# A change to a kernel

A Trainium2 kernel in raw Bass. Each change is traced through the code before it is run; then its result is given, and at the end why.

## The inputs

From the reference program:

~~~python
D_MODEL = 1024
BATCH = 1
SEQ = 512
DEPTH = 1
CHUNK = 64
N_MEM = 256
A_HEADS = 8
A_HEAD_DIM = 64
A_WIDTH = A_HEADS * A_HEAD_DIM
DECAY_LORA = 64
AAA_LORA = 64
GATE_LORA = 128
LNX_EPS = 64e-5
B_BLOCKS = 8
B_WIDTH = 512
B_BLOCK_DIM = B_WIDTH // B_BLOCKS
B_CONV = 4
LRU_C = 8.0
X_HEADS = 4
X_HEAD_DIM = D_MODEL // X_HEADS
D_FF = 2816
FFN_CONV = 3
NORM_EPS = 1e-6
RWKV_COLS = 3 * A_WIDTH + DECAY_LORA + AAA_LORA + GATE_LORA
P_IN = RWKV_COLS + 2 * B_WIDTH + 2 * D_MODEL
DEPTH_2 = 2
DEEPNORM_ALPHA = (2 * DEPTH_2) ** 0.25
DEEPNORM_BETA = (8 * DEPTH_2) ** -0.25
LN_EPS = 1e-5
RMS_EPS = 1e-6
NUM_BUCKETS = 32
REL_MAX_DIST = 2048
REL_HEADS = 4
GDN_HEADS = 6
GDN_DK = 128
GDN_DV = 128
GDN_CONV = 4
GDN_CHUNK = 64
GDN_QK = GDN_HEADS * GDN_DK
GDN_V = GDN_HEADS * GDN_DV
SWA_CONFIGS = ((128, 1), (512, 4), (2048, 16))
SWA_GROUPS = len(SWA_CONFIGS)
SWA_HEADS = 4
SWA_HEAD_DIM = 64
SWA_BLOCK = 128
SWA_QKV = SWA_GROUPS * SWA_HEADS * SWA_HEAD_DIM
DIFF_HEADS = 4
def setup_inputs(seed=0):
    out = dict(first_inputs(seed))
    for name, value in second_inputs(seed + 1).items():
        if name != "x":
            out[name + "_2"] = value
    return out
def setup_inputs(seed=0):
    import zlib
    import numpy as np
    out = dict(_drawn_inputs(seed))
    spreads = {}
    factors = {'k_k': 8.0,
     'k_a': 2.711,
     'lnx_g': 3.281,
     'lnx_b': 8.0,
     'conv_b_b': 3.028,
     'b_rg_a': 8.0,
     'b_rg_x': 8.0,
     'norm_x_g': 8.0,
     'norm_mem_g': 6.599,
     'ffn_conv_b': 4.787,
     'rel_bias_2': 4.539,
     'gdn_norm_w_2': 5.49,
     'diff_lambda_2': 8.0,
     'diff_norm_w_2': 6.988,
     'gla_w_gate_2': 3.25,
     'gla_b_gate_2': 8.0,
     'gla_norm_w_2': 7.445,
     'ffn_conv_b_2': 6.484}
    for name, (base, spread) in spreads.items():
        noise = np.random.default_rng([zlib.crc32(name.encode()), seed]).standard_normal(out[name].shape)
        drawn = base * np.exp(spread * noise) if base else spread * noise
        out[name] = jnp.asarray(drawn.astype(out[name].dtype))
    for name, factor in factors.items():
        out[name] = (out[name] * factor).astype(out[name].dtype)
    return out
~~~

## The kernel

This version passes the check below. Parts that the changes do not touch are left out, as marked.

~~~python
from contextlib import ExitStack, contextmanager
import math
import numpy as np
import concourse.bass as bass
from concourse import mybir
F32 = mybir.dt.float32
F32R = mybir.dt.float32r
ALU = mybir.AluOpType
ACT = mybir.ActivationFunctionType
AX_X = mybir.AxisListType.X
P = 128
S, D = 512, 1024
NT, ND = S // P, D // P
# ... lines 14 to 51 left out
    at = np.cumsum([0] + [len(x) for x in parts])
    which = np.concatenate(parts)
    pad = -len(which) % 512
    which = np.concatenate([which, np.full(pad, 32)])
# ... lines 56 to 87 left out
    def at(self, name, kb, *shape, dtype=F32):
        STAGES[0] += 1
        return self.nc.alloc_sbuf_tensor_at(f"{name}_{STAGES[0]}", list(shape), dtype,
                                            offset=self.base + int(kb * 1024))
# ... lines 92 to 97 left out
class Weights:
# ... lines 99 to 106 left out
        self.source, self.order, self.after, self.unit, self.groups = [], {}, {}, {}, {}
# ... lines 108 to 134 left out
        self.after[name, n] = len(self.source)
# ... lines 136 to 143 left out
        self.after[name, g] = len(self.source)
# ... lines 145 to 173 left out
    def split_low(self, eng, end, on=None):
        while self.lows < min(len(self.source), end):
# ... lines 176 to 178 left out
            (on or self.nc.vector).tensor_tensor(self.low[c % SPLIT][:, 0:w], self.raw[c % RAW][:, 0:w],
                                                 self.high[c % SPLIT][:, 0:w].bitcast(F32),
                                                 ALU.subtract).then_inc(self.low_done, 1)
# ... lines 182 to 227 left out
    def sums_rows(self, pe, PS, name, g, tokens, high, low, after=None):
# ... lines 229 to 248 left out
class Fold:
    def __init__(self, nc, R, prefix, x, gain, high, low, sq, acc, rstd, var):
        self.nc, self.x, self.gain, self.high, self.low = nc, x, gain, high, low
        self.S = {n: R[prefix + n] for n in FOLD}
        self.sq, self.acc, self.rstd, self.var = sq, acc, rstd, var
    def act(self, act, k):
        self.nc.scalar.activation(self.high[:, k, :], self.x[:, k, :], ACT.Copy,
                                  scale=self.gain[:, k:k + 1]).then_inc(self.S["high_ok"], 1)
        if k >= 2:
            act.wait_ge(self.S["acc_ok"], k - 1)
        self.nc.scalar.activation(self.sq[k % 2][:], self.x[:, k, :], ACT.Square).then_inc(self.S["sq_ok"], 1)
    def dve(self, dve, k):
        dve.wait_ge(self.S["high_ok"], k + 1)
        self.nc.vector.scalar_tensor_tensor(self.low[:, k, :], self.x[:, k, :], self.gain[:, k:k + 1],
                                            self.high[:, k, :].bitcast(F32), ALU.mult,
                                            ALU.subtract).then_inc(self.S["low_ok"], 1)
    def pool(self, pool, k):
        pool.wait_ge(self.S["sq_ok"], k + 1)
# ... lines 267 to 272 left out
    def pe(self, pe, C):
        pe.wait_ge(self.S["acc_ok"], ND - 1)
        self.nc.tensor.matmul(self.var, C["over_d"][:], self.acc[:], start=True, stop=False)
        pe.wait_ge(self.S["sq_ok"], ND)
        self.nc.tensor.matmul(self.var, C["over_d"][:], self.sq[(ND - 1) % 2][:], start=False,
                              stop=True).then_inc(self.S["var_ok"], 1)
    def act_rstd(self, act, C):
        act.wait_ge(self.S["var_ok"], 1)
        self.nc.scalar.activation(self.rstd[:], self.var, ACT.Ln, bias=C["rms_eps"][:, 0:1]).then_inc(
            self.S["rstd_ok"], 1)
        act.wait_ge(self.S["rstd_ok"], 1)
        self.nc.scalar.activation(self.rstd[:], self.rstd[:], ACT.Exp, scale=-0.5).then_inc(self.S["rstd_ok"], 1)
FOLD = ("high_ok", "low_ok", "sq_ok", "acc_ok", "var_ok", "rstd_ok")
class LayerNorm:
    def __init__(self, nc, R, prefix, x, ready, gain, minus_gain, bias, high, low, arena, PS):
        self.nc, self.x, self.ready, self.gain, self.bias, self.high, self.low = nc, x, ready, gain, bias, high, low
        self.S = {n: R[prefix + n] for n in LN}
        self.minus_gain = minus_gain
# ... lines 291 to 307 stand in the diff
        self.nc.scalar.activation(self.sq[k % 2][:], self.x[:, k, :], ACT.Square).then_inc(self.S["sq_ok"], 1)
    def pool_half(self, pool):
        for k in range(2):
            self.ready(pool, k)
        self.nc.gpsimd.tensor_tensor(self.half[:], self.x[:, 0, :], self.x[:, 1, :], ALU.add).then_inc(
            self.S["half_ok"], 1)
        for k in (2, 3):
            self.ready(pool, k)
            pool.wait_ge(self.S["half_ok"], k - 1)
            self.nc.gpsimd.tensor_tensor(self.half[:], self.half[:], self.x[:, k, :], ALU.add).then_inc(
                self.S["half_ok"], 1)
    def pool(self, pool, k):
        gp = self.nc.gpsimd
        pool.wait_ge(self.S["zc_ok"], k + 1)
        if k == 0:
            gp.tensor_copy(self.sum[:], self.x[:, 0, :]).then_inc(self.S["sum_ok"], 1)
            pool.wait_ge(self.S["sq_ok"], 1)
            gp.tensor_copy(self.squares[:], self.sq[0][:]).then_inc(self.S["squares_ok"], 1)
        else:
            pool.wait_ge(self.S["sum_ok"], k)
            gp.tensor_tensor(self.sum[:], self.sum[:], self.x[:, k, :], ALU.add).then_inc(self.S["sum_ok"], 1)
            pool.wait_ge(self.S["sq_ok"], k + 1)
            pool.wait_ge(self.S["squares_ok"], k)
            gp.tensor_tensor(self.squares[:], self.squares[:], self.sq[k % 2][:], ALU.add).then_inc(
                self.S["squares_ok"], 1)
    def pe_centre(self, pe, C):
        pe.wait_ge(self.S["half_ok"], 3)
        self.nc.tensor.matmul(self.centre, C["over_half"][:], self.half[:], start=True, stop=True).then_inc(
            self.S["centre_ok"], 1)
# ... lines 337 to 347 stand in the diff
    def act_stats(self, act, C):
        act.wait_ge(self.S["e1_ok"], 1)
        self.nc.scalar.activation(self.mean2[:], self.e1, ACT.Square).then_inc(self.S["mean2_ok"], 1)
        act.wait_ge(self.S["var_ok"], 1)
        self.nc.scalar.activation(self.rstd[:], self.mean2[:], ACT.Ln, bias=C["ln_eps"][:, 0:1]).then_inc(
# ... lines 353 to 373 stand in the diff
        self.nc.scalar.activation(self.high[:, k, :], self.x[:, k, :], ACT.Identity,
                                  bias=self.bias[:, k:k + 1]).then_inc(self.S["high_ok"], 1)
    def dve_low(self, dve, k):
        dve.wait_ge(self.S["scaled"], k + 1)
        dve.wait_ge(self.S["high_ok"], k + 1)
# ... lines 379 to 390 stand in the diff
    sems = [nc.alloc_semaphore(f"{name}_{STAGES[0]}") for name in names]
    with nc.Block(no_gpsimd_drain=True) as block:
        yield block, dict(zip(names, sems, strict=True))
    nc.clear_and_free_semaphores(sems)
    nc.all_engine_barrier(sem_only=True)
def split_high(nc, act, src, high, k, done):
    nc.scalar.activation(high[:, k, :], src[:, k, :], ACT.Copy).then_inc(done, 1)
def split_low(nc, dve, src, high, low, k, high_done, done):
    dve.wait_ge(high_done, k + 1)
    nc.vector.tensor_tensor(low[:, k, :], src[:, k, :], high[:, k, :].bitcast(F32), ALU.subtract).then_inc(done, 1)
# ... lines 401 to 405 left out
def attention(nc, C, PS, items, width, values, loads=(), loaded=None):
    with stage(nc, "scores_ready", "logits_ready", "max_ready", "exp_ready", "probs_ready", "turned", "turned_sb",
               "pv_ready", "out_ready", "own") as (
            block, scores_ready, logits_ready, max_ready, exp_ready, probs_ready, turned, turned_sb, pv_ready,
            out_ready, own), Memory(nc) as mem:
# ... lines 411 to 460 left out
        def _(dve):
            steps = Steps(dve, own)
            def weigh(t):
# ... lines 464 to 468 left out
                if more:
# ... lines 470 to 473 left out
                    nc.vector.scalar_tensor_tensor(L[par][:, a:b], L[par][:, a:b], tot[:, par, 0:1], L[par][:, c:d],
                                                   ALU.mult, ALU.subtract).then_inc(probs_ready, 1)
# ... lines 476 to 546 left out
def mixer_region(nc, C, W, PS, A, E, x, constants, scratch, bias_row, rows_stored, gates, keep):
# ... lines 548 to 550 left out
    sq, acc, rstd = [E.at("sq", kb, P, S) for kb in (68, 70)], E.at("acc", 72, P, S), E.at("rstd", 74, P, S)
# ... lines 552 to 556 left out
    squares, norm = [E.at("k_square", kb, P, S) for kb in (82, 84)], [E.at("k_norm", kb, P, S) for kb in (86, 88)]
    scaled, gate = E.at("scaled", 98, P, S), [E.at("gate", kb, P, S) for kb in (90, 92, 94, 96)]
# ... lines 559 to 567 left out
    with region(nc, "gain", *(f"x{k}" for k in range(ND)), "constants", "filled", "raw_read", "conved", "gates", "ga",
                "tanh", "decay", "den", "twice", "root", "u", "ux", "one", "scan", "yb", "mixed", "wide", "lora", "gated",
                "kn", "squared", "head_sums", "k_norm", "kn_done", "own", "rest", "score", "rows", "row_out", "tables", *(f"out{b}" for b in range(4)),
                "lam_act", "lam_dve", *FOLD) as (block, R):
        fold = Fold(nc, R, "", x, C["norm_mix_g"], high, low, sq, acc, rstd, PS[6][:])
        @block.sync
        def _(sp):
            sp.dma_start(table[0:32, :], A["rel_bias"]).then_inc(R["tables"], 16)
            sp.dma_start(hot[:], A["one_hot"]).then_inc(R["tables"], 16)
            sp.dma_start(C["norm_mix_g"][:], A["norm_mix_g"]).then_inc(R["gain"], 16)
# ... lines 578 to 589 left out
        def _(pe):
# ... lines 591 to 596 left out
            W.sums(pe, PS, "mix_in", W.groups["mix_in"][0], high, low, R["low_ok"])
# ... lines 598 to 600 left out
            for i in range(4, len(blocks)):
                name, n = blocks[i]
                W.sums(pe, PS, name, [(n, 0)], high, low)
                if i in (5, 7, 9, 11):
# ... lines 605 to 608 left out
                    else:
                        pe.wait_ge(R["rstd_ok"], 1)
# ... lines 611 to 623 left out
                if 21 <= i < 21 + NA:
# ... lines 625 to 630 left out
                    nc.tensor.matmul(PS[6 + j % 2][:], C["pair_ones"][:], squares[j % 2][:], start=True,
                                     stop=True).then_inc(R["head_sums"], 1)
        @block.scalar
        def _(act):
# ... lines 635 to 640 left out
            act.wait_ge(R["gain"], 16)
# ... lines 642 to 648 left out
            for i, (name, n) in enumerate(blocks):
# ... lines 650 to 654 left out
                if i < 2 * NB and i % 2 == 0:
                    nc.scalar.activation(p[:], p[:], ACT.Identity, bias=C["b_in"][:, n:n + 1]).then_inc(
# ... lines 657 to 660 left out
                elif name == "mix_in":
# ... lines 662 to 667 left out
                    nc.scalar.activation(M[:, n, :], p[:], ACT.Identity, bias=C["b_in"][:, n:n + 1],
# ... lines 669 to 712 left out
                if i in (14, 16, 18, 20):
                    j = (i - 14) // 2
                    act.wait_ge(R["lora"], j + 1)
                    if j == 0:
                        act.wait_ge(R["low_ok"], ND)
                        act.wait_ge(R["sq_ok"], ND)
# ... lines 719 to 722 left out
                if i in (19, 20, 22, 23):
# ... lines 724 to 727 left out
                    nc.scalar.activation(squares[j % 2][:], KN[:, j, :], ACT.Square).then_inc(R["squared"], 1)
                if 22 <= i < 22 + NA:
# ... lines 730 to 733 left out
                    nc.scalar.activation(norm[j % 2][:], PS[6 + j % 2][:], ACT.Sqrt).then_inc(R["k_norm"], 1)
            act.wait_ge(R["raw_read"], len(blocks))
        @block.vector
        def _(dve):
            steps = Steps(dve, R["own"])
# ... lines 739 to 743 left out
            dve.wait_ge(R["rstd_ok"], 2)
# ... lines 745 to 760 left out
            def lambdas_end():
# ... lines 762 to 764 left out
                nc.vector.tensor_tensor(lam8, lam8, col[:, 2, :], ALU.subtract).then_inc(R["lam_dve"], 1)
# ... lines 766 to 786 left out
            def unit(j):
                dve.wait_ge(R["k_norm"], j + 1)
                p = norm[j % 2]
# ... lines 790 to 792 left out
            def rest(j):
# ... lines 794 to 798 left out
                steps.one(nc.vector.tensor_scalar(scaled[:], BV[:, j, :], 1.0, C["k_a"][:, j:j + 1], ALU.subtract,
                                                  ALU.mult))
                steps(nc.vector.tensor_tensor_scan(CU[:, j, :], C["restart"][:], LD[:, j, :], 0.0, ALU.mult, ALU.add))
                steps(nc.vector.scalar_tensor_tensor(k, scaled[:], 1.0, k, ALU.add, ALU.mult))
                dve.wait_ge(R["kn_done"], j + 1)
                nc.vector.tensor_tensor(BV[:, j, :], BV[:, j, :], KN[:, j, :], ALU.mult).then_inc(R["rest"], 1)
            for i, (name, n) in enumerate(blocks):
# ... lines 806 to 812 left out
                W.freed(nc.vector.tensor_tensor(raw[i % 3][:], W.bank(PS, name, n)[:], rstd[:], ALU.mult), name, n)
# ... lines 814 to 869 left out
    _, at = one_hot_positions()
# ... lines 871 to 879 left out
def merge_region(nc, C, W, PS, A, E, x, gates, keep):
# ... lines 881 to 896 left out
    with region(nc, "mem_in", "x_in", "g_in", "a_in", "b_in", "squashed", "mean", "centred", "bonus", "valued", "y_sq",
# ... lines 898 to 900 left out
        norm = Fold(nc, R, "", x, C["norm_x_g"], x_high, x_low, x_sq, x_acc, x_rstd, PS[6][:])
# ... lines 902 to 909 left out
        def _(pe):
            def mean(j):
# ... lines 912 to 941 left out
                    nc.tensor.matmul(PS[6][:, 0:NMEM], C["over_d"][:], mem_acc[:], start=True, stop=False)
                    pe.wait_ge(R["mem_sq"], ND)
                    nc.tensor.matmul(PS[6][:, 0:NMEM], C["over_d"][:], mem_sq[(ND - 1) % 2][:], start=False,
                                     stop=True).then_inc(R["mem_var"], 1)
# ... lines 946 to 1097 left out
        def _(dve):
            steps = Steps(dve, R["own"])
            W.split_low(dve, c0 + SPLIT)
            for j in range(NA):
                dve.wait_ge(R["mean"], j + 1)
                nc.vector.tensor_tensor(Y[:, j, :], Y[:, j, :], PS[6 + j % 2][:], ALU.subtract).then_inc(
                    R["centred"], 1)
            for kk in range(ND):
                dve.wait_ge(R["mem_high"], kk + 1)
                nc.vector.scalar_tensor_tensor(mem_low[:, kk, :], mem[:, kk, :], C["norm_mem_g"][:, kk:kk + 1],
                                               mem_high[:, kk, :].bitcast(F32), ALU.mult, ALU.subtract).then_inc(
                    R["mem_low"], 1)
            def scaled(j):
# ... lines 1111 to 1119 left out
            def y_split(j):
                dve.wait_ge(R["y_high"], j + 1)
                nc.vector.tensor_tensor(y_low[:, j, :], Y[:, j, :], y_high[:, j, :].bitcast(F32),
                                        ALU.subtract).then_inc(R["y_low"], 1)
            for part in range(parts):
# ... lines 1125 to 1130 left out
                if part in (5, 6):
                    for j in (2 * part - 10, 2 * part - 9):
                        dve.wait_ge(R["yb_high"], j + 1)
                        nc.vector.tensor_tensor(b_low[:, j, :], YB[:, j, :], b_high[:, j, :].bitcast(F32),
                                                ALU.subtract).then_inc(R["yb_low"], 1)
# ... lines 1136 to 1144 left out
            for n in range(ND):
# ... lines 1146 to 1160 left out
                if n:
                    dve.wait_ge(R["m_high"], n)
                    nc.vector.tensor_tensor(low[:, n - 1, :], first[(n - 1) % 2][:], high[:, n - 1, :].bitcast(F32),
                                            ALU.subtract).then_inc(R["m_low"], 1)
# ... lines 1165 to 1168 left out
            nc.vector.tensor_tensor(low[:, ND - 1, :], first[(ND - 1) % 2][:], high[:, ND - 1, :].bitcast(F32),
                                    ALU.subtract).then_inc(R["m_low"], 1)
# ... lines 1171 to 1180 left out
            dve.wait_ge(R["rstd_ok"], 2)
# ... lines 1182 to 1198 left out
def first_recurrence_region(nc, C, PS, A, E, x, M, KN, BV, Y):
# ... lines 1200 to 1210 left out
    def at(n, g):
        return G * n + g + 1
# ... lines 1213 to 1222 left out
    with region(nc, "a_sums", "t_sums", "tt_sums", "w_ready", "t_ready", "tt_ready", "masked", "v_turned", "ab", "ak", "rk_scored",
# ... lines 1224 to 1543 left out
        def _(dve):
            def exponents(n):
# ... lines 1546 to 1551 left out
                nc.vector.tensor_tensor(X0[:], CU[:, :, t], mid, ALU.subtract).then_inc(R["sub"], 1)
                nc.vector.tensor_tensor(X5[:], CU[:, :, t], LD[:, :, t], ALU.subtract).then_inc(R["sub"], 1)
                dve.wait_ge(R["sub"], 4 * n + 2)
                nc.vector.tensor_tensor(LD[:, :, t], X0[:], LD[:, :, t], ALU.subtract).then_inc(R["sub"], 1)
                if n:
                    dve.wait_ge(R["b_turned"], n)
                nc.vector.tensor_tensor(X3[:], last, CU[:, :, t], ALU.subtract).then_inc(R["sub"], 1)
# ... lines 1559 to 1612 left out
            def rhs(n):
# ... lines 1614 to 1618 left out
                nc.vector.tensor_tensor(R_[:], RI[n % 2][:], PS[6][:], ALU.subtract).then_inc(R["r"], 1)
# ... lines 1620 to 1651 left out
            nc.vector.tensor_tensor(C["gd_low"][:], w_gd[:], C["gd_high"][:].bitcast(F32), ALU.subtract).then_inc(
                R["filled"], 1)
            nc.vector.tensor_tensor(C["ba_low"][:], w_ba[:], C["ba_high"][:].bitcast(F32), ALU.subtract).then_inc(
                R["filled"], 1)
            dve.wait_ge(R["lam_exp"], 1)
            nc.vector.tensor_tensor(C["lam"][:], e[:, 0:1], e[:, 1:2], ALU.subtract).then_inc(R["lam"], 1)
# ... lines 1658 to 1741 left out
def recurrence_region(nc, C, PS, E, QKVZ, BETA, GAM, O, keep):
# ... lines 1743 to 1756 left out
    def at(n, g):
        return G * n + g + 1
# ... lines 1759 to 1762 left out
    with region(nc, "a_sums", "t_sums", "tt_sums", "spread", "betas", "kk", "kq", "k_turned", "v_turned", "t_turned",
# ... lines 1764 to 1946 left out
        def _(act):
# ... lines 1948 to 2061 left out
            nc.scalar.activation(sums[:, :, done], sums[:, :, done], ACT.Exp, scale=-0.5).then_inc(R["rstd"], 1)
            act.wait_ge(R["log"], 3)
            nc.scalar.activation(sums[:, :, end], sums[:, :, end], ACT.Exp, scale=-0.5).then_inc(R["rstd"], 1)
        @block.vector
        def _(dve):
            def decays(n, g):
# ... lines 2068 to 2072 left out
                nc.vector.tensor_tensor(tail[:, n, a:b], wide(6 + g)[:, :, P - 1], col[:, n, a:b],
                                        ALU.subtract).then_inc(R["tail_sub"], 1)
# ... lines 2075 to 2129 left out
            def rhs(n, g):
# ... lines 2131 to 2135 left out
                nc.vector.tensor_tensor(R_[:, a:b, :], VR[n % 2][:, a:b, :], wide(6 + g), ALU.subtract).then_inc(R["r"], 1)
# ... lines 2137 to 2189 left out
            dve.wait_ge(R["rstd"], 1)
            dve.wait_ge(R["og"], at(n, 1))
            nc.vector.tensor_tensor(O[:, 0:H, done], O[:, 0:H, done], rs[:, :, done], ALU.mult).then_inc(R["final"], 1)
            dve.wait_ge(R["rstd"], 2)
            nc.vector.tensor_tensor(O[:, 0:H, end], O[:, 0:H, end], rs[:, :, end], ALU.mult).then_inc(R["final"], 1)
            dve.wait_ge(R["final"], 2)
# ... lines 2196 to 2239 left out
class ChunkKeys:
    def __init__(self, nc, R, places, first):
        self.nc, self.S, self.first = nc, R, first
# ... lines 2243 to 2253 left out
        o, at = slice(64 * half, 64 * half + 64), i * 2 * P + (h // 2) * P
# ... lines 2255 to 2259 left out
    def dve(self, dve, n):
        v, S, cu = self.nc.vector, self.S, self.CU[:, :, chunk(n)]
# ... lines 2262 to 2265 left out
        v.tensor_tensor(self.parts(QH[:]), self.parts(cu), mid.broadcast_to(near), ALU.subtract).then_inc(S["sub"], 1)
        v.tensor_tensor(self.parts(self.KX[:]), end.broadcast_to(near), self.parts(cu), ALU.subtract).then_inc(S["sub"], 1)
        v.tensor_tensor(KE[:], self.CU[:, :, e:e + 1].broadcast_to([P, 2, P]), cu, ALU.subtract).then_inc(S["sub"], 1)
# ... lines 2269 to 2272 left out
        v.tensor_tensor(self.F[:], mid.broadcast_to([P, 2, subs, subs]),
                        end.rearrange("p j i c -> p j c i").broadcast_to([P, 2, subs, subs]), ALU.subtract).then_inc(
# ... lines 2275 to 2278 left out
        a, S, b = self.nc.scalar, self.S, self.steps(n, 7)
# ... lines 2280 to 2292 left out
        g, S, t = self.nc.gpsimd, self.S, chunk(n)
# ... lines 2294 to 2313 left out
def odd_mixer_region(nc, C, PS, E, O, keep):
# ... lines 2315 to 2318 left out
    nmax, tot, gain = E.at("nmax", 128, P, 2, 2), E.at("tot", 128.125, P, 2, 2), E.at("gain", 128.25, P, 1)
# ... lines 2320 to 2322 left out
    with region(nc, "scores", "logits", "max", "exp", "probs", "turned", "turned_sb", "pv", "out", "own", "a_sums", "k_turned",
# ... lines 2324 to 2441 left out
        def _(act):
# ... lines 2443 to 2520 left out
            nc.scalar.activation(QKR[:, 0:4, :], QKR[:, 0:4, :], ACT.Exp, scale=-0.5).then_inc(R["rstd"], 1)
            act.wait_ge(R["log"], 3)
            nc.scalar.activation(qk[:, 0:DH, :], qk[:, 0:DH, :], ACT.Exp, scale=-0.5).then_inc(R["rstd"], 1)
        @block.vector
        def _(dve):
            steps = Steps(dve, R["own"])
# ... lines 2527 to 2542 left out
            def weigh(t):
# ... lines 2544 to 2549 left out
                nc.vector.scalar_tensor_tensor(L[p][:, 0:w], L[p][:, 0:w], tot[:, p, 0:1], L[p][:, w:2 * w], ALU.mult,
                                               ALU.subtract).then_inc(R["probs"], 1)
# ... lines 2552 to 2570 left out
            nc.vector.tensor_scalar(gain[:], C["diff_norm"][:], 1.0 - LAM_INIT, None, ALU.mult).then_inc(R["gain"], 1)
# ... lines 2572 to 2590 left out
            dve.wait_ge(R["rstd"], 1)
            dve.wait_ge(R["og"], NT)
            o = O[:, DH:DH + GH, :]
            nc.vector.tensor_tensor(o, o, QKR[:, 0:4, :], ALU.mult).then_inc(R["final"], 1)
            dve.wait_ge(R["gain"], 1)
            dve.wait_ge(R["rstd"], 2)
            o = O[:, 0:DH, :]
            nc.vector.scalar_tensor_tensor(o, o, gain[:, 0:1], qk[:, 0:DH, :], ALU.mult, ALU.mult).then_inc(R["final"], 1)
            dve.wait_ge(R["final"], 2)
# ... lines 2600 to 2608 left out
def residual_region(nc, C, W, PS, A, x, o, keep):
# ... lines 2610 to 2614 left out
    sq, acc, rstd = [A.at("sq", kb, P, S) for kb in (8, 10)], A.at("acc", 12, P, S), A.at("rstd", 14, P, S)
    sq2, acc2, rstd2 = [A.at("sq2", kb, P, S) for kb in (8, 10)], A.at("acc2", 12, P, S), keep["rstd"]
    qk, vs, QKVZ, BETA, GAM = keep["qk"], keep["vs"], keep["QKVZ"], keep["BETA"], keep["GAM"]
    buf, square = [A.at("conv", kb, P, S) for kb in (2, 4)], A.at("squares", 68, P, 2 * GDN_HEADS, S)
    rs = A.at("head_rs", 92, P, GDN_HEADS, S)
    z, e, na = A.at("z", 8, GDN_HEADS, S), A.at("e", 10, GDN_HEADS, S), A.at("na", 12, GDN_HEADS, 1)
    taps, bias = C["ffn_conv_w"], C["ffn_conv_b"]
    with region(nc, "o_high", "o_low", "gate_ready", "conved", "silu", "squared", "summed", "sum_read", "head_ln",
                "head_rstd", "head_scaled", "gates", "gates_scaled", "gate_act", "gate_dve", "act_ready", "product", "f_high", "f_low", "scaled", "value_ok",
                "own", "biases", "final", "cols", "cols_ok", *FOLD, *(f"last_{n}" for n in FOLD)) as (block, R):
        ffn_norm = Fold(nc, R, "", x, C["norm_ffn_g"], high, low, sq, acc, rstd, PS[6][:])
# ... lines 2626 to 2630 left out
        def _(pe):
            for group in W.groups["co"]:
                W.sums(pe, PS, "co", group, high_o, low_o, R["o_low"])
            W.sums(pe, PS, "ffn_in", W.groups["ffn_in"][0], high, low, R["low_ok"])
# ... lines 2635 to 2637 left out
            for group in W.groups["ffn_out"]:
                W.sums(pe, PS, "ffn_out", group, FH, FL, R["f_low"])
# ... lines 2640 to 2674 left out
        def _(act):
# ... lines 2676 to 2691 left out
            for n in range(ND):
                W.split_high(act, W.ahead("ffn_out", n))
                W.evacuated(act, "ffn_out", n)
# ... lines 2695 to 2733 left out
            nc.scalar.activation(z[:], z[:], ACT.Identity, bias=C["gdn_dt"][:, 0:1]).then_inc(R["gate_act"], 1)
# ... lines 2735 to 2768 left out
        def _(dve):
            steps = Steps(dve, R["own"])
# ... lines 2771 to 2777 left out
            def product_low(i):
                dve.wait_ge(R["f_high"], i + 1)
                nc.vector.tensor_tensor(FL[:, i, :], g[i % 2][:], FH[:, i, :].bitcast(F32),
                                        ALU.subtract).then_inc(R["f_low"], 1)
# ... lines 2782 to 2787 left out
            dve.wait_ge(R["rstd_ok"], 2)
            for i in range(NF):
                W.split_low(dve, W.ahead("ffn_in", 2 * i))
                W.wait(dve, "ffn_in", 2 * i)
                W.freed(nc.vector.tensor_tensor(raw[:], W.bank(PS, "ffn_in", 2 * i)[:], rstd[:], ALU.mult),
# ... lines 2793 to 2802 left out
                W.freed(nc.vector.tensor_tensor(val[:], W.bank(PS, "ffn_in", 2 * i + 1)[:], rstd[:], ALU.mult),
# ... lines 2804 to 2808 left out
            for n in range(ND):
                add_to_x("ffn_out", n)
# ... lines 2811 to 2839 left out
            for n in range(12):
# ... lines 2841 to 2864 left out
                if n >= 4:
                    k = n - 4
                    nc.vector.scalar_tensor_tensor(x[:, k, :], x[:, k, :], C["norm_final_g"][:, k:k + 1], rstd2[:],
                                                   ALU.mult, ALU.mult).then_inc(R["final"], 1)
            for gr in range(2):
                W.split_low(dve, W.ahead("swa_v", gr))
            dve.wait_ge(R["final"], ND)
# ... lines 2872 to 2878 left out
def layer_region(nc, C, W, PS, A, x, O, layer, odd=None, out=None):
    mixed, ffn_in, ffn_out = ("even_out", "odd_out")[layer], f"ffn_in_{layer}", f"ffn_out_{layer}"
# ... lines 2881 to 2884 left out
    taps, bias = C["ffn_conv_w2"][:, layer, :, :], C["ffn_conv_b2"][:, layer, :]
    keys = None
    with region(nc, "o_high", "o_low", "act_ready", "product", "f_high", "f_low", "own", "biases", "gd", "gd_ok", "gate_in",
                "decays", "z", "z_exp", "z_log", "z_done", "cleared", "sub", "exps", "prods", "stored", *(f"a_{n}" for n in LN), *(f"b_{n}" for n in LN)) as (block, R):
        if odd:
            keys = ChunkKeys(nc, R, odd["keys"], 0)
            z, e, gla_gate = A.at("z", 8, P, 2, S), A.at("e", 12, P, 2, S), A.at("gla_gate", 4, 16, 2 * P)
        norm_a, norm_b = (
            LayerNorm(nc, R, prefix, x, lambda eng, k, name=name: W.evacuated(eng, name, k), C["ln_g"][:, i, :],
                      C["minus_g"][:, i, :], C["ln_b"][:, i, :], high, low, A, PS)
            for prefix, name, i in (("a_", mixed, 2 * layer), ("b_", ffn_out, 2 * layer + 1)))
        @block.sync
        def _(sp):
            W.load(sp, (W.end("diff_v") if odd else W.end(ffn_out)) + SPLIT + RAW)
            if out is not None:
                for k in range(ND):
                    sp.wait_ge(R["b_x_final"], k + 1)
# ... lines 2902 to 2904 left out
        def _(pe):
# ... lines 2906 to 2908 left out
            for i, group in enumerate(W.groups[mixed]):
                W.sums(pe, PS, mixed, group, high_o, low_o, R["o_low"] if i == 0 else None)
                if i == 2:
                    norm_a.pe_centre(pe, C)
            norm_a.pe_stats(pe, C)
            stream(ffn_in, 0, 1, R["a_low_ok"])
            stream(ffn_in, 1, None)
            for i, group in enumerate(W.groups[ffn_out]):
                W.sums(pe, PS, ffn_out, group, FH, FL, R["f_low"] if i < 5 else None)
                if i == 13:
                    norm_b.pe_centre(pe, C)
            norm_b.pe_stats(pe, C)
            if odd:
                stream("gla_qkr", 0, 1, R["b_low_ok"])
# ... lines 2923 to 2931 left out
                for n in range(2):
                    nc.tensor.matmul(PS[6 + n][:], gla_gate[:, chunk(n)], odd["GD"][:], start=True, stop=True).then_inc(
# ... lines 2934 to 2939 left out
        def _(act):
            W.split_high(act, W.first(mixed) + SPLIT)
            for k in range(8):
                split_high(nc, act, O, high_o, k, R["o_high"])
            def norm_in(norm, name):
                for n in range(ND):
                    W.split_high(act, W.ahead(name, n))
                    for k in range(5) if n == 4 else (n,) if n > 4 else ():
# ... lines 2948 to 2955 stand in the diff
                nc.scalar.activation(g[i % 2][:], g[i % 2][:], ACT.Silu).then_inc(R["act_ready"], 1)
                W.split_high(act, W.ahead(ffn_in, 2 * i + 1))
                act.wait_ge(R["product"], i + 1)
# ... lines 2959 to 2970 stand in the diff
                for t in range(NT):
                    W.freed(nc.scalar.activation(dst[:, :, t, :], W.bank(PS, name, 0, t)[:].rearrange(
                        "p (n f) -> p n f", f=P), ACT.Copy), name, 0, t)
            for n in range(8):
                W.split_high(act, W.ahead("gla_qkr", n))
                W.wait(act, "gla_qkr", n)
                if n < 2:
                    W.freed(nc.scalar.activation(odd["QKR"][:, n, :], W.bank(PS, "gla_qkr", n)[:], ACT.Copy,
                                                 scale=64 ** -0.5), "gla_qkr", n)
                else:
                    W.freed(nc.scalar.activation(odd["QKR"][:, n, :], W.bank(PS, "gla_qkr", n)[:],
                                                 ACT.Copy if n < 4 else ACT.Silu), "gla_qkr", n)
                if n == 3:
                    act.wait_ge(R["gd"], 1)
                    nc.scalar.activation(odd["GD"][:], PS[6][0:16, :], ACT.Copy).then_inc(R["gd_ok"], 1)
                if n == 6:
                    for b in range(2):
                        act.wait_ge(R["decays"], b + 1)
                        nc.scalar.activation(z[:, b, :], PS[6 + b][:], ACT.Identity, bias=C["gla_b"][:, b:b + 1]).then_inc(
                            R["z"], 1)
            rows("gla_v", odd["vg"])
# ... lines 2992 to 2995 left out
            for n in range(8):
                W.split_high(act, W.ahead("diff_qk", n))
                W.wait(act, "diff_qk", n)
                W.freed(nc.scalar.activation(odd["qk"][:, n, :], W.bank(PS, "diff_qk", n)[:], ACT.Copy), "diff_qk", n)
# ... lines 3000 to 3004 left out
            rows("diff_v", odd["vd"])
# ... lines 3006 to 3009 left out
        def _(dve):
            steps = Steps(dve, R["own"])
            W.split_low(dve, W.first(mixed) + SPLIT)
            for k in range(8):
                split_low(nc, dve, O, high_o, low_o, k, R["o_high"], R["o_low"])
            def norm_in(norm, name):
                for n in range(ND):
                    W.split_low(dve, W.ahead(name, n))
                    W.wait(dve, name, n)
                    if name == ffn_out:
                        dve.wait_ge(R["a_x_final"], n + 1)
                    W.freed(nc.vector.scalar_tensor_tensor(x[:, n, :], x[:, n, :], ALPHA, W.bank(PS, name, n)[:],
# ... lines 3022 to 3035 stand in the diff
                                        ALU.subtract).then_inc(R["f_low"], 1)
            norm_in(norm_a, mixed)
            for i in range(NF):
                W.split_low(dve, W.ahead(ffn_in, 2 * i))
                W.wait(dve, ffn_in, 2 * i)
                if i >= 2:
                    dve.wait_ge(R["f_low"], i - 1)
                W.freed(causal_conv(nc, steps, g[i % 2][:], W.bank(PS, ffn_in, 2 * i)[:], taps[:, i, :],
# ... lines 3044 to 3054 left out
            norm_in(norm_b, ffn_out)
            if odd:
# ... lines 3057 to 3060 left out
                for n in range(8):
# ... lines 3062 to 3066 left out
                    if n == 2:
                        dve.wait_ge(R["z_log"], 1)
                        dve.wait_ge(R["z_done"], 2)
                        nc.vector.tensor_tensor(z[:], z[:], e[:], ALU.subtract).then_inc(R["z_done"], 1)
                        dve.wait_ge(R["z_done"], 3)
                        nc.vector.tensor_scalar(z[:], z[:], 1.0 / GLA_TAU, None, ALU.mult).then_inc(R["z_done"], 1)
                    if n == 3:
                        dve.wait_ge(R["z_done"], 4)
                        for b in range(2):
                            nc.vector.tensor_tensor_scan(CU[:, b, :], C["restart"][:], z[:, b, :], 0.0, ALU.mult,
                                                         ALU.add).then_inc(R["z_done"], 1)
                    if n == 4:
                        dve.wait_ge(R["z_done"], 6)
                        keys.dve(dve, 0)
                W.split_low(dve, W.ahead("diff_v", 0))
# ... lines 3082 to 3097 stand in the diff
                    W.evacuated(pool, "gla_qkr", n)
                keys.pool(pool, 0)
                pool.wait_ge(R["prods"], 12)
ONE = lambda blocks: [[(n, 0)] for n in range(blocks)]
PROJECTIONS = [
    ("mix_in", trios(MIX_ORDER)), ("mix_gate_a", ONE(8)), ("mix_gate_b", ONE(8)),
    ("ck", [(0, 4, 2), (4, 4, 2)], "rows"), ("cv", [(0, 4, 2), (4, 4, 2)], "rows"),
    (["branch_a", "branch_b"], {n: [(b, 0) for b in range(8)] for n in ("branch_a", "branch_b")}),
    ("mix_out", trios(range(8))), ("cq", trios(range(8))),
    ("co", trios(range(8))), ("ffn_in", trios(range(2 * NF))), ("ffn_out", deep_blocks()),
# ... lines 3108 to 3113 left out
CONSTANTS = [
    ("ident", (P, P)), ("over_d", (P, P)), ("pair_ones", (P, P)), ("pair_mean", (P, P)), ("mean_head", (P, P)),
# ... lines 3116 to 3129 left out
def build(nc, A, out, scratch):
    with Memory(nc) as keep, ExitStack() as banks:
# ... lines 3132 to 3134 left out
        C, constants = {}, []
# ... lines 3136 to 3176 left out
        residual_region(nc, C, W, PS, E, x, o, {
            "rows_stored": rows_stored, "biases": (near[0::3], near[1::3] + near[2::3]), "BETA": BETA, "GAM": GAM,
            "qk": qk, "vs": vs, "QKVZ": QKVZ, "rstd": E.at("rstd_last", 14, P, S),
# ... lines 3180 to 3207 left out
        layer_region(nc, C, W, PS, E, x, OE, 0, odd={
            "qk": qk, "vd": vd, "QKR": QKR, "vg": vg, "GD": GD, "keys": keys, "gla_gate": A["gla_gate"], "biases": far})
        odd_mixer_region(nc, C, PS, E, OD, {"qk": qk, "vd": vd, "QKR": QKR, "vg": vg, "keys": keys, "TZ": TZ})
        layer_region(nc, C, W, PS, E, x, OD, 1, out=out)
# ... lines 3212 to 3231 left out
def shape_constants():
# ... lines 3233 to 3241 left out
    return {
        "ident": np.eye(P, dtype=f), "over_d": np.full((P, P), 1.0 / D, f), "pair_ones": same64,
# ... lines 3244 to 3249 left out
def kernel(**inputs):
    import concourse.bacc as _bacc
    from concourse.bass_utils import run_bass_kernel_spmd as _run
    I = {k: np.asarray(v) for k, v in inputs.items()}
    w_in, b_in = I["w_in"][0], I["b_in"][0]
    even, odd = I["w_in_even_2"][0], I["w_in_odd_2"][0]
    g = 2 * GDN_HEADS
    a = shape_constants()
    a.update({
# ... lines 3259 to 3264 left out
        "ffn_in": tiled(paired(I["w_ffn_in"][0])), "ffn_out": tiled(I["w_ffn_out"][0]),
# ... lines 3266 to 3268 left out
        "diff_qk": tiled(odd[:, 0:1024]), "diff_v": tiled(odd[:, 1024:1536]),
        "gla_qkr": tiled(np.concatenate([odd[:, 1536:2048], odd[:, 2560:3072]], axis=1)),
        "gla_v": tiled(odd[:, 2048:2560]), "w_gd": rows_of(odd[:, 3072:]), "odd_out": tiled(I["w_out_odd_2"][0]),
# ... lines 3272 to 3295 left out
    for name, v in a.items():
        arrays[f"in_{name}_dram"] = np.ascontiguousarray(v)
        A[name] = nc.dram_tensor(f"in_{name}_dram", v.shape, F32, kind="ExternalInput").ap()
# ... lines 3299 to 3304 left out
~~~

## The check

Each version is built for the chip and then run in the instruction-level simulator with its race detector on. The run must end, and the outputs must be finite and agree with the reference within bounds. A version can fail by a data race, a semaphore race, a deadlock, NaN or inf, wrong values, a read of memory that it has not written, or a refusal by the build. The simulator fills memory that was never written with NaN and refuses most reads of bytes that still belong to an earlier tile.

## Change 1, to the kernel above

~~~diff
--- before.py
+++ after.py
@@ -291,17 +291,20 @@
         a = arena
         self.sq = [a.at("ln_sq", 8, P, 512), a.at("ln_sq", 10, P, 512)]
         self.sum, self.squares = a.at("ln_sum", 12, P, 512), a.at("ln_squares", 14, P, 512)
-        self.rstd, self.mean = a.at("ln_rstd", 0, P, 512), a.at("ln_mean", 2, P, 512)
+        self.rstd = a.at("ln_rstd", 0, P, 512)
         self.half, self.mean2 = a.at("ln_half", 4, P, 512), a.at("ln_mean2", 6, P, 512)
         self.centre, self.e1, self.e2 = PS[6][:], PS[7][:], PS[6][:]
     def dve_centre(self, dve, n):
         for k in range(5) if n == 4 else (n,) if n > 4 else ():
             if k == 0:
-                dve.wait_ge(self.S["centre_ok"], 1)
+                dve.wait_ge(self.S["centre_sb"], 1)
             self.ready(dve, k)
-            self.nc.vector.tensor_tensor(self.x[:, k, :], self.x[:, k, :], self.centre,
+            self.nc.vector.tensor_tensor(self.x[:, k, :], self.x[:, k, :], self.half[:],
                                          ALU.subtract).then_inc(self.S["zc_ok"], 1)
     def act(self, act, k):
+        if k == 0:
+            act.wait_ge(self.S["centre_ok"], 1)
+            self.nc.scalar.activation(self.half[:], self.centre, ACT.Copy).then_inc(self.S["centre_sb"], 1)
         act.wait_ge(self.S["zc_ok"], k + 1)
         if k >= 2:
             act.wait_ge(self.S["squares_ok"], k - 1)
@@ -337,11 +340,12 @@
     def pe_stats(self, pe, C):
         pe.wait_ge(self.S["sum_ok"], ND - 1)
         self.nc.tensor.matmul(self.e1, C["over_d"][:], self.sum[:], start=True, stop=False)
+        pe.wait_ge(self.S["centre_sb"], 1)
+        pe.wait_ge(self.S["squares_ok"], ND - 1)
+        self.nc.tensor.matmul(self.e2, C["over_d"][:], self.squares[:], start=True, stop=False)
         pe.wait_ge(self.S["zc_ok"], ND)
         self.nc.tensor.matmul(self.e1, C["over_d"][:], self.x[:, ND - 1, :], start=False, stop=True).then_inc(
             self.S["e1_ok"], 1)
-        pe.wait_ge(self.S["squares_ok"], ND - 1)
-        self.nc.tensor.matmul(self.e2, C["over_d"][:], self.squares[:], start=True, stop=False)
         pe.wait_ge(self.S["sq_ok"], ND)
         self.nc.tensor.matmul(self.e2, C["over_d"][:], self.sq[(ND - 1) % 2][:], start=False, stop=True).then_inc(
             self.S["e2_ok"], 1)
@@ -353,21 +357,24 @@
             self.S["rstd_ok"], 1)
         act.wait_ge(self.S["rstd_ok"], 1)
         self.nc.scalar.activation(self.rstd[:], self.rstd[:], ACT.Exp, scale=-0.5).then_inc(self.S["rstd_ok"], 1)
+    def dve_mean(self, dve, k):
+        dve.wait_ge(self.S["sq_ok"], k + 1)
+        self.nc.vector.tensor_tensor(self.x[:, k, :], self.x[:, k, :], self.e1, ALU.subtract).then_inc(
+            self.S["mean_off"], 1)
     def dve_stats(self, dve):
+        dve.wait_ge(self.S["e1_ok"], 1)
+        dve.wait_ge(self.S["mean2_ok"], 1)
+        self.dve_mean(dve, 0)
         dve.wait_ge(self.S["e2_ok"], 1)
-        dve.wait_ge(self.S["mean2_ok"], 1)
         self.nc.vector.tensor_tensor(self.mean2[:], self.e2, self.mean2[:], ALU.subtract).then_inc(
             self.S["var_ok"], 1)
+        for k in range(1, 4):
+            self.dve_mean(dve, k)
         dve.wait_ge(self.S["rstd_ok"], 2)
-        self.nc.vector.tensor_tensor(self.mean[:], self.e1, self.rstd[:], ALU.mult).then_inc(self.S["mean_ok"], 1)
     def dve_scale(self, dve, k):
-        v, x = self.nc.vector, self.x[:, k, :]
-        v.scalar_tensor_tensor(x, x, self.gain[:, k:k + 1], self.rstd[:], ALU.mult, ALU.mult).then_inc(
-            self.S["own"], 1)
-        if k == 0:
-            dve.wait_ge(self.S["mean_ok"], 1)
-        dve.wait_ge(self.S["own"], k + 1)
-        v.scalar_tensor_tensor(x, self.mean[:], self.minus_gain[:, k:k + 1], x, ALU.mult, ALU.add).then_inc(
+        x = self.x[:, k, :]
+        dve.wait_ge(self.S["mean_off"], k + 1)
+        self.nc.vector.scalar_tensor_tensor(x, x, self.gain[:, k:k + 1], self.rstd[:], ALU.mult, ALU.mult).then_inc(
             self.S["scaled"], 1)
     def act_high(self, act, k):
         act.wait_ge(self.S["scaled"], k + 1)
@@ -379,12 +386,38 @@
         self.nc.vector.scalar_tensor_tensor(self.low[:, k, :], self.x[:, k, :], self.bias[:, k:k + 1],
                                             self.high[:, k, :].bitcast(F32), ALU.add,
                                             ALU.subtract).then_inc(self.S["low_ok"], 1)
-    def pool_final(self, pool, k):
-        pool.wait_ge(self.S["low_ok"], k + 1)
-        self.nc.gpsimd.tensor_scalar(self.x[:, k, :], self.x[:, k, :], self.bias[:, k:k + 1], None,
-                                     ALU.add).then_inc(self.S["x_final"], 1)
-LN = ("half_ok", "centre_ok", "zc_ok", "sq_ok", "sum_ok", "squares_ok", "e1_ok", "e2_ok", "mean2_ok", "var_ok",
-      "rstd_ok", "mean_ok", "own", "scaled", "high_ok", "low_ok", "x_final")
+    def act_final(self, act, k):
+        self.nc.scalar.activation(self.x[:, k, :], self.x[:, k, :], ACT.Identity,
+                                  bias=self.bias[:, k:k + 1]).then_inc(self.S["x_final"], 1)
+    def dve_split(self, dve):
+        for k in range(4):
+            self.dve_scale(dve, k)
+            self.dve_mean(dve, k + 4)
+            self.dve_low(dve, k)
+        self.dve_scale(dve, 4)
+        for k in range(5, ND):
+            self.dve_scale(dve, k)
+            self.dve_low(dve, k - 1)
+        self.dve_low(dve, ND - 1)
+    def dve_last(self, dve):
+        for k in range(4):
+            self.dve_scale(dve, k)
+            self.dve_mean(dve, k + 4)
+        for k in range(4, ND):
+            self.dve_scale(dve, k)
+    def act_split(self, act):
+        for k in range(ND + 2):
+            if k < ND:
+                self.act_high(act, k)
+            if k >= 2:
+                act.wait_ge(self.S["low_ok"], k - 1)
+                self.act_final(act, k - 2)
+    def act_last(self, act):
+        for k in range(ND):
+            act.wait_ge(self.S["scaled"], k + 1)
+            self.act_final(act, k)
+LN = ("half_ok", "centre_ok", "centre_sb", "zc_ok", "sq_ok", "sum_ok", "squares_ok", "e1_ok", "e2_ok", "mean2_ok", "var_ok",
+      "rstd_ok", "mean_off", "scaled", "high_ok", "low_ok", "x_final")
 @contextmanager
 def region(nc, *names):
     STAGES[0] += 1
@@ -2948,8 +2981,7 @@
                         norm.act(act, k)
                 norm.act_stats(act, C)
             norm_in(norm_a, mixed)
-            for k in range(ND):
-                norm_a.act_high(act, k)
+            norm_a.act_split(act)
             for i in range(NF):
                 W.split_high(act, W.ahead(ffn_in, 2 * i))
                 W.evacuated(act, ffn_in, 2 * i)
@@ -2959,12 +2991,12 @@
                 nc.scalar.activation(FH[:, i, :], g[i % 2][:], ACT.Copy).then_inc(R["f_high"], 1)
             norm_in(norm_b, ffn_out)
             if not odd:
+                norm_b.act_last(act)
                 return
             act.dma_start(gla_gate[:], odd["gla_gate"]).then_inc(R["gate_in"], 16)
             for dst, src in odd["biases"]:
                 act.dma_start(dst, src).then_inc(R["biases"], 16)
-            for k in range(ND):
-                norm_b.act_high(act, k)
+            norm_b.act_split(act)
             def rows(name, dst):
                 W.split_high(act, W.ahead(name, 0))
                 W.wait(act, name, 0)
@@ -3022,14 +3054,10 @@
                                                            ALU.mult, ALU.add), name, n)
                     norm.dve_centre(dve, n)
                 norm.dve_stats(dve)
-                for k in range(ND):
-                    norm.dve_scale(dve, k)
-                    if name == ffn_out and not odd:
-                        dve.wait_ge(R["b_scaled"], k + 1)
-                        nc.vector.tensor_scalar(x[:, k, :], x[:, k, :], norm.bias[:, k:k + 1], None,
-                                                ALU.add).then_inc(R["b_x_final"], 1)
-                    else:
-                        norm.dve_low(dve, k)
+                if name == ffn_out and not odd:
+                    norm.dve_last(dve)
+                else:
+                    norm.dve_split(dve)
             def product_low(i):
                 dve.wait_ge(R["f_high"], i + 1)
                 nc.vector.tensor_tensor(FL[:, i, :], g[i % 2][:], FH[:, i, :].bitcast(F32),
@@ -3082,16 +3110,14 @@
                 dve.wait_ge(R["b_x_final"], ND)
         @block.gpsimd
         def _(pool):
-            def norm_in(norm, final):
+            def norm_in(norm):
                 norm.pool_half(pool)
                 for k in range(ND - 1):
                     norm.pool(pool, k)
-                if final:
-                    for k in range(ND):
-                        norm.pool_final(pool, k)
-            norm_in(norm_a, True)
-            norm_in(norm_b, bool(odd))
+            norm_in(norm_a)
+            norm_in(norm_b)
             if odd:
+                pool.wait_ge(R["b_low_ok"], 1)
                 nc.gpsimd.memset(keys.wide[0][:, 0:16 * P], 0.0).then_inc(R["cleared"], 1)
                 pool.wait_ge(R["cleared"], 1)
                 for n in range(4):
~~~

### Trace

**Step 1. Hunks in order.**
- `__init__`: `self.mean` (arena 2 KB) is dropped.
- `dve_centre`: waits `centre_sb`, reads SBUF `half` (arena 4 KB) instead of PS[6].
- `act`: at k=0 waits `centre_ok` and copies PS[6] into `half`, incrementing `centre_sb`.
- `pe_stats`: the first e2 matmul (PS[6]) moves before the last e1 matmul (PS[7]) and gains a `centre_sb` wait.
- `dve_mean`, `dve_stats`, `dve_scale`: x − e1 is formed in place, then one scale; `mean_off` replaces `mean_ok` and `own`.
- `pool_final` becomes `act_final`; `dve_split`, `dve_last`, `act_split` and `act_last` are added; `LN` is renamed in part.
- Layer ACT, DVE and Pool bodies call these; Pool waits `b_low_ok` 1 before its memset.

**Step 2. Who owns `half`?** Pool writes it three times, `half_ok` 3. PE waits 3, reads it, and increments `centre_ok`. ACT waits `centre_ok` 1 before overwriting it, so Pool's writes and PE's read are finished. DVE waits `centre_sb` 1. The last DVE read is block 7, `zc_ok` 8. The next printed writers at 4 KB are Pool for norm_b, behind `ready` of `ffn_out`, whose evacuations stand later on DVE and wait for `a_x_final`; and the `gla_gate` DMA on ACT. The latter follows `act_stats`, and ACT has waited `zc_ok` up to 8. Both are ordered.

**Step 3. Does the new DVE-on-ACT wait close a cycle?** At n=4 ACT has issued `split_high(ahead(name, 4))` and enters `act(0)`. DVE has done `split_low` to the same end and stands at `centre_sb`. Before, ACT stopped at `zc_ok` 1, which needed DVE, which needed `centre_ok`; so both engines stood at these same points waiting on PE. Now ACT waits PE directly and DVE waits ACT. ACT's new wait needs nothing from DVE beyond what PE already needed. After it: `zc_ok` 1, sq 0, and so on. No cycle.

**Step 4. PS[6] and PS[7].** The copy of centre finishes before PE's e2 start, by `centre_sb`. The e2 group opens while e1 is open, but in another bank, so clearing written-bits touches only PS[6]. `squares_ok` 7 needs sq 0..6. sq 6 needs `zc_ok` 7 and `squares_ok` 5; sq 7 needs `zc_ok` 8 and `squares_ok` 6. None of these needs e1, so waiting squares before the e1 stop is satisfiable.

The Trainium skill's PSUM page states that two engines on one bank and quadrant collide, reads included. ACT reads e1 for `mean2`; DVE's first e1 read waits `mean2_ok` 1. PE's last write to PS[7] is behind `e1_ok`. Then DVE is alone on PS[7] while PE may finish e2 in PS[6].

**Step 5. PS[7] is now read longer, up to `dve_mean(7)`. Who writes it next?** In norm_a, PE goes to `ffn_in`, whose first matmuls may start at `a_low_ok` 1 while means 5..7 are pending. The bank table of W is left out; the printed regions use PS[6] and PS[7] for side work while W's streams run (`PS[6 + j % 2]`, the decays beside `gla_qkr`), which fits W staying on the other six. The next printed writer of PS[7] is norm_b's e1, behind its `sum_ok` 7. In the odd case the decays matmul to PS[7] is queued after a stream taking `b_low_ok`; the last contraction block needs low 7, which stands after mean 7 on DVE. No printed line conflicts.

**Step 6. x in place.** `dve_mean(k)` overwrites x[k]. Earlier readers: ACT Square, covered by `sq_ok` k+1; Pool sums 0..6, covered by `sum_ok` 7 then `e1_ok`; PE on x[7], covered by `e1_ok`. Its own read of the centred value is covered through `zc_ok` 8 → `e1_ok`. `dve_scale(k)` waits `mean_off` k+1.

Trips: means 0..3 occur in `dve_stats`; scale 0 (needs 1), mean 4, low 0; scale 3 (needs 4), mean 7, low 3; scale 4 (needs 5, has 8); scale 5, low 4; scale 7, low 6; low 7. All eight blocks are covered in order, so increments on `scaled` and `low_ok` name the right block.

**Step 7. `act_split` against `dve_split`.** ACT: high 0, high 1, high 2, then `low_ok` 1 and final 0. low 0 needs `high_ok` 1 only. Middle: k=5 high 5 needs `scaled` 6, issued before low 4; final 3 needs `low_ok` 4, already issued. k=6: final 4 needs low 4, which needs high 4. End: k=7 high 7 needs `scaled` 8, and scale 7 precedes low 6; final 5 needs low 5. k=8 and 9 take `low_ok` 7 and 8. No cycle. Final k overwrites x[k] after low k finished, and low k waited high k, so both readers are done.

**Step 8. Last layer.** `dve_last` runs scale and mean without low. `act_last` waits `scaled` k+1 and writes final. SP waits `b_x_final` k+1, which now comes from ACT alone. The former DVE writer and Pool writer are gone, so `b_x_final` has no second incrementer. `return` in ACT follows `act_last`.

**Step 9. Removed Pool waits.** `pool_final` carried `low_ok` 1..8 before the memset; now only 1. What is live between low 1 and low 8? Among others x, `high`, `low`, `rstd` (0–2 KB), e1. PE reads `high` and `low` in `gla_qkr` after low 8, so a memset over them would also have damaged the earlier version. The memset spans 16·128·4 = 8192 bytes; if it began in the arena over `rstd` it would also cover `gla_gate` at 4 KB, which another queue loads. The placement of `keys` is left out. The FH and FL reads of `ffn_out` precede `e1_ok` on PE, hence precede `low_ok` 1. Nothing printed stays exposed.

**Step 10. Values, names and legality.** gain·rstd·(z − mean) equals the old sum. `mean2` still uses mean of z and E[z²]. `LN` has 17 names before and after; `centre_sb` and `mean_off` are declared, and the removed `own` is no longer read under a prefix. `mean_off` 8 is waited by scale 7. ACT reading PSUM into SBUF and DVE with one PSUM input are both legal. The variance is still formed from e2 before `rstd`, with `mean2` written by DVE after ACT's write.

**Step 11. Weighing.** No fault follows from the printed lines. The riskiest new access is `dve_mean` on PS[7] up to block 7 while PE streams on; it is closed by the next printed PE write to PS[7] lying behind norm_b's `sum_ok` or the full `b_low_ok`. Second is the earlier memset, resting on unseen placement. The forecast is that the version passes.

Verdict before the run: it passes the check (chance of passing: 86 in 100).

### Result

The version passed the check.

## Why change 1 passed

A near version failed with a data race:

~~~text
RaceCondition: Single-core race (core 0)
READ(f_low_276_15068) without proper synchronization with prior op WRITE(k_about_259_15051) which is Pool instruction #263, but this READ is only synchronized with Pool instructions through #256.
Prior Instruction I-19494 :  PL Memset out=[dt.float32@k_about_259_15051_set:[[2176, 128], [1, 2048]]] mode=Const constant=0  update:S[cleared_280]++1
Current Instruction I-17286 :  PE Matmult out=[dt.float32@bank1_set:[[512, 128], [1, 512]]] in=[dt.float32r@f_low_276_15068_set+9216:[[11264, 128], [1, 512]], dt.float32r@w_high3_7_set+256:[[1024, 128], [1, 128]]] start_tensor_calc=False stop_tensor_calc=False tile_size=(128, 128) tile_position=(0, 0) 
~~~

From that version to this one:

~~~diff
--- before.py
+++ after.py
@@ -3118,4 +3118,5 @@
             norm_in(norm_b)
             if odd:
+                pool.wait_ge(R["b_low_ok"], 1)
                 nc.gpsimd.memset(keys.wide[0][:, 0:16 * P], 0.0).then_inc(R["cleared"], 1)
                 pool.wait_ge(R["cleared"], 1)
~~~

The easiest place to break was the Pool memset of `keys.wide[0]`. The removed `pool_final` calls carried `low_ok` waits 1 to 8. Without them, Pool's last norm waits are at `norm.pool(pool, 6)`: `zc_ok` 7, `sq_ok` 7, `sum_ok` 6 and `squares_ok` 6. None needs the last `ffn_out` block, so PE may still be reading `FL`.

The near version shows it. Memset I-19494 writes `k_about_259_15051`, and Matmult I-17286 reads `f_low_276_15068`, with no order between them. The message thereby shows that the two overlap in SBUF. The read is likely one of the last `ffn_out` matmuls.

`pool.wait_ge(R["b_low_ok"], 1)` closes it. The first `low_ok` needs `scaled` 1, then `rstd_ok` 2, `var_ok` and `e2_ok`. PE increments `e2_ok` in `norm_b.pe_stats`, issued after every `ffn_out` group. The Trainium skill's TensorE page states that matmuls start and complete in program order, so all reads of `FL` are over. That order and the chain of waits in the code decide the case. One count suffices for `FL`; eight are not needed.

On a chip. No chip run of this version is shown, and a pass in the simulator leaves that open.

The trace in hindsight. The forecast was right. Step 9 decided it: "The FH and FL reads of `ffn_out` precede `e1_ok` on PE, hence precede `low_ok` 1." It listed the removed waits and closed the exact buffer that the near run blames, though step 11 ranked PS[7] as the riskiest access instead. Step 5 rested on the left-out bank table of W, and step 9 on the left-out placement of `keys`; the message supplies the latter in part, an overlap with `f_low`. The passing run settles both doubts for the checker only.

To carry over. When a removed block held an engine's waits, list what each wait ordered for the next write on that engine, then check that the substitute wait lies behind the last reader of every buffer sharing those bytes, here PE's reads of `FL` in the final `ffn_out` matmuls.
